# A change to a kernel

A Trainium2 kernel in raw Bass. Each change is traced through the code before it is run; then its result is given, and at the end why.

## The inputs

From the reference program:

~~~python
D_MODEL = 1024
BATCH = 1
SEQ = 256
DEPTH = 2
DEC_BATCH = 8
DEC_SEQ = 8
PAST_LEN = 2048
PAGE_SIZE = 128
MIX_WIDTH = D_MODEL
GLA_HEADS = 4
GLA_WIDTH = MIX_WIDTH // 2
GLA_DV = GLA_WIDTH // GLA_HEADS
GLA_DK = GLA_DV // 2
GLA_KW = GLA_HEADS * GLA_DK
GLA_RANK = 16
GLA_GATE_NORM = 16.0
GDN_HEADS = 4
GDN_WIDTH = MIX_WIDTH - GLA_WIDTH
GDN_DK = GDN_WIDTH // GDN_HEADS
GDN_DV = GDN_DK
CONV_W = 4
CHUNK = 64
PEER_HEADS = 8
PEER_QDIM = 256
PEER_HALF = PEER_QDIM // 2
N_KEYS = 128
N_EXPERTS = N_KEYS * N_KEYS
PEER_TOPK = 16
PEER_BLOCK = 256
PLE_DIM = 256
EPS = 1e-6
SPLIT_SIZES = (GLA_KW, GLA_KW, GLA_WIDTH, GLA_WIDTH, GLA_RANK, 3 * GDN_WIDTH, GDN_WIDTH, GDN_HEADS, GDN_HEADS)
IN_WIDTH = sum(SPLIT_SIZES)
kernel_name = 'hybrid_gla_gdn_peer_step'
~~~

The reference program's inputs, by name, type and shape:

~~~text
x_prompt: float32 [1, 256, 1024]
x_sample: float32 [8, 8, 1024]
state_gla: float32 [2, 8, 4, 64, 128]
state_gdn: float32 [2, 8, 4, 128, 128]
state_conv: float32 [2, 8, 3, 1536]
p_prompt: float32 [2, 1, 256, 256]
p_sample: float32 [2, 8, 8, 256]
norm_mix: float32 [2, 1024]
w_in: float32 [2, 1024, 3608]
w_gla_up: float32 [2, 16, 256]
b_gla_gate: float32 [2, 256]
gla_norm: float32 [2, 128]
conv_w: float32 [2, 4, 1536]
gdn_a_log: float32 [2, 4]
gdn_dt_bias: float32 [2, 4]
gdn_norm: float32 [2, 128]
w_out: float32 [2, 1024, 1024]
norm_ffn: float32 [2, 1024]
w_peer_q: float32 [2, 1024, 2048]
peer_sub_keys: float32 [2, 8, 2, 128, 128]
peer_u: float32 [2, 16384, 1024]
peer_v: float32 [2, 16384, 1024]
norm_ple: float32 [2, 1024]
w_ple_gate: float32 [2, 1024, 1024]
b_ple_gate: float32 [2, 1024]
w_ple_proj: float32 [2, 256, 1024]
norm_final: float32 [1024]
~~~

## The kernel

This version passes the check below. Parts that the changes do not touch are left out, as marked.

~~~python
from contextlib import ExitStack
import concourse.bass as bass
from concourse import mybir
F32 = mybir.dt.float32
U32 = mybir.dt.uint32
ALU = mybir.AluOpType
ACT = mybir.ActivationFunctionType
AX = mybir.AxisListType.X
P = 128
EPS = 1e-6
GATE_NORM = 16.0
LOWEST = -3.0e38
TILES = 3
# ... lines 14 to 16 left out
TOPK = 16
G = 8
WCOLS = 256
RING = 5
BANK = 512
def hybrid_trunk(nc, x_prompt, x_sample, state_gla, state_gdn, state_conv, p_prompt, p_sample,
# ... lines 23 to 26 left out
    DEPTH, NB, HG, DK, DV = state_gla.shape
    HD = state_gdn.shape[2]
    SEQ, D = x_prompt.shape[1:]
# ... lines 30 to 32 left out
    KD = D // P
    NEXP = peer_u.shape[1]
    HP, NK = peer_sub_keys.shape[1], peer_sub_keys.shape[3]
# ... lines 36 to 49 left out
    STEPS = [HP, HP, HP // 2]
    NSTEP = sum(STEPS)
# ... lines 52 to 60 left out
    with ctx:
# ... lines 62 to 64 left out
        xn = sb("xn", [P, TILES, D])
        aT = sb("aT", [P, KD, TILES * P])
        wring = sb("wring", [P, RING, KD, WCOLS])
        par_rows = sb("par_rows", [P, P])
        par = sb("par", [P, 76])
        PAR_MIX, PAR_FFN, PAR_PLE, PAR_CONV, PAR_GLA, PAR_GDN, PAR_BG = 0, 8, 16, 24, 72, 73, 74
        gain_row = sb("gain_row", [P, D])
        bias_row = gain_row[0:1, :]
# ... lines 73 to 75 left out
        ones = sb("ones", [P, P])
# ... lines 77 to 88 left out
        ssq = sb("ssq", [P, 4])
        rstd = sb("rstd", [P, 4])
# ... lines 91 to 120 left out
        def view(off, *dims, rows=P):
            n = 1
            for d in dims:
                n *= d
            assert off + n <= ARENA, (off, dims)
            v = arena[0:rows, off:off + n]
            if len(dims) == 2:
                v = v.rearrange("p (a b) -> p a b", b=dims[1])
            elif len(dims) == 3:
                v = v.rearrange("p (a b c) -> p a b c", b=dims[1], c=dims[2])
            return v
# ... lines 132 to 185 left out
        SUM_BANK = [(6, 7, 6), (7, 7, 6)]
        OUT_UNITS = [(0, m) for m in range(4)] + [(i, m) for m in range(4) for i in (1, 2)]
        LAST_UNIT = [3, 10, 11]
        MIX_BANK = (3, 7, 6)
# ... lines 190 to 195 stand in the diff
        keys_n = view(0, 2 * HP, P)
        qT = view(26112, 2, TILES * P)
        scores = view(16384, NSTEP, 2, NK)
        keysT = view(21504, 2 * HP, NK)
        diag = view(23552, G, P)
        onehot = view(24576, 2, TOPK, TOPK)
        cand = view(25088, TOPK, TOPK)
        cand2 = view(25344, TOPK * TOPK)
# ... lines 204 to 209 stand in the diff
        HEADS = [1, 2, 3, 4, 5, 6, 7, 0]
        POS = {hd: n for n, hd in enumerate(HEADS)}
        pe_beside, act_beside, dve_beside = {}, {}, {}
        for n_, hd_ in enumerate(HEADS[2:]):
            a_ = 4 * n_
# ... lines 215 to 220 left out
        for i_ in range(2):
            b_ = PER_TILE * (i_ + 1)
            dve_beside[b_] = [("add", i_)]
            act_beside[b_ + 1] = [("square", i_)]
            dve_beside[b_ + 2] = [("mean", i_)]
            act_beside[b_ + 2] = [("root", i_)]
            dve_beside[b_ + 3] = [("scale", i_)]
            pe_beside[b_ + 3, 1] = [("turn", i_)]
            act_beside[b_ + 5] = [("turn", i_)]
            for m_, at_ in enumerate((6, 7, 10, 11)):
                pe_beside[b_ + at_, 0] = [("embed", i_, m_, 0)]
# ... lines 232 to 237 stand in the diff
            return ps[:, 4 + m if i == 2 else 6 + m % 2, 0:WCOLS]
        def emb_of(i, m):
            if i == 2:
                return ps[:, 2 + m // 2, WCOLS * (m % 2):WCOLS * (m % 2 + 1)]
            return ps[:, 6 + m % 2, WCOLS:2 * WCOLS]
        def score_of(i):
            return ps[:, 2 + i // 2, 256 * (i % 2):256 * (i % 2) + 2 * NK]
        def bank(n, rows=P, cols=BANK):
            return ps[0:rows, n, 0:cols]
        def heads(n, rows=P, cols=P):
            return ps[0:rows, n, 0:NH * P].rearrange("p (a b) -> p a b", b=P)[:, :, 0:cols]
        def sem(name):
            return ctx.enter_context(nc.semaphore(name))
# ... lines 251 to 256 stand in the diff
            layer_sems.append(sem(name))
            return layer_sems[-1]
# ... lines 259 to 264 left out
        rows_loaded = lsem("rows_loaded")
# ... lines 266 to 270 left out
        par_ready = lsem("par_ready")
        pT_ready = lsem("pT_ready")
        hist_ready = lsem("hist_ready")
        sq_done = lsem("sq_done")
        var_ready = lsem("var_ready")
        std_ready = lsem("std_ready")
# ... lines 277 to 282 stand in the diff
        soft_ready = lsem("soft_ready")
        g_ready = lsem("g_ready")
# ... lines 285 to 308 left out
        tail_ready = lsem("tail_ready")
        conv_rows_ready = lsem("conv_rows_ready")
# ... lines 311 to 317 stand in the diff
        v2_T = lsem("v2_T")
        v2tok_ready = lsem("v2tok_ready")
# ... lines 320 to 367 left out
        idx_ready = lsem("idx_ready")
        x_ready = lsem("x_ready")
        u_loaded = [lsem(f"u_loaded{r}") for r in range(G)]
        v_loaded = [lsem(f"v_loaded{r}") for r in range(G)]
        u_free = lsem("u_free")
# ... lines 373 to 377 left out
        ple_mm = lsem("ple_mm")
        ple_sig = lsem("ple_sig")
        ple_done = lsem("ple_done")
        act_step = lsem("act_step")
        dve_step = lsem("dve_step")
# ... lines 383 to 388 left out
            def after(self, ins):
                self.n += 1
                ins.then_inc(self.own, 1)
            def settle(self):
                self.eng.wait_ge(self.own, self.n)
# ... lines 394 to 407 left out
        def _(sp):
            sp.dma_start(h[:, 0:2, :], xp).then_inc(x_loaded, 16)
            sp.dma_start(h[0:64, 2, :], xs).then_inc(x_loaded, 16)
            sp.dma_start(h[64:P, 2, :], xs).then_inc(x_loaded, 16)
            with sp.Fori(0, DEPTH) as layer:
# ... lines 413 to 423 left out
                sp.dma_start(ptok[:, 0:2, :], pp).then_inc(ptok_loaded, 16)
                sp.dma_start(ptok[0:64, 2, :], pz).then_inc(ptok_loaded, 16)
                sp.dma_start(ptok[64:P, 2, :], pz).then_inc(ptok_loaded, 16)
# ... lines 427 to 433 left out
                sp.dma_start(w_up[:, :], of(w_gla_up, layer)).then_inc(small_loaded, 16)
# ... lines 435 to 440 left out
                def load_block(n):
                    t, c = blocks[n]
                    if n >= B_PQ + RING:
                        sp.wait_ge(q_mm, 1 + 2 * (n - RING - B_PQ))
                    elif n >= RING:
                        sp.wait_ge(block_used, n - RING + 1)
                    sp.dma_start(wring[:, n % RING, :, :],
                                 t[bass.ds(layer, 1), :, c:c + WCOLS].rearrange(
# ... lines 449 to 451 left out
                sp.dma_start(gain_row[:, :], row(norm_ffn, layer).to_broadcast([P, D])
                             ).then_inc(rows_loaded, 16)
# ... lines 454 to 478 stand in the diff
            for t, value in ((ident, 0.0), (twin, 0.0), (ones, 1.0), (zero, 0.0), (incl64, 1.0),
                             (incl128, 1.0), (low128, 1.0), (sub16, 1.0), (incl8, 1.0), (low8, 1.0),
                             (same8, 1.0), (seqmask, 1.0), (half_of, 1.0), (reset, 1.0), (ba, 0.0), (gst, 0.0),
                             (eps, EPS), (table_base, 0.0), (hid, 0.0)):
# ... lines 483 to 513 left out
            with pool.Fori(0, DEPTH) as layer:
                pool.wait_ge(xT_done, 1)
# ... lines 516 to 587 left out
                for q4 in range(NQUAD):
                    step = q4 // 4
                    if q4 % 4 == 0:
                        pool.wait_ge(idx_ready, step + 1)
                    for n in range(Q4 * q4, Q4 * q4 + Q4):
                        at = idx_u[:, step % 3, n % TOPK:n % TOPK + 1]
                        pool.wait_ge(u_free, n + 1)
                        pool.indirect_dma_start(
                            urow[:, n % G, :], None, u_l,
                            bass.IndirectOffsetOnAxis(ap=at, axis=0)).then_inc(u_loaded[n % G], 16)
                    for n in range(Q4 * q4, Q4 * q4 + Q4):
                        at = idx_u[:, step % 3, n % TOPK:n % TOPK + 1]
                        pool.wait_ge(v_free, n + 1)
                        pool.indirect_dma_start(
                            vrow[:, n % G, :], None, v_l,
                            bass.IndirectOffsetOnAxis(ap=at, axis=0)).then_inc(v_loaded[n % G], 16)
                pool.wait_ge(u_free, G + NSTEP * TOPK)
                pool.wait_ge(v_free, G + NSTEP * TOPK)
# ... lines 606 to 621 left out
            return (0, 1, 2) if k < INNER else (0, 1)
        def evacuations(upto, who):
# ... lines 624 to 640 stand in the diff
                R = ROWS[i]
                act.wait_ge(go_mm if which == 0 else do_mm, n + 1)
                if which == 0:
                    act.wait_ge(att_ready, 3)
                act.activation(squares(which, i).rearrange("p (a b) -> p a b", b=R),
                               heads(3 + i, P, R), ACT.Square).then_inc(on_sq, 1)
            def out_log(which, n):
                i = ORDER[which][n]
                act.wait_ge(on_sum, TILES * which + n + 1)
                act.activation(squares(which, i), bank(SUM_BANK[which][n], cols=NH * ROWS[i]), ACT.Ln,
                               bias=eps[:, 0:1], scale=1.0 / P).then_inc(on_ln, 1)
            def out_inverse(which, n):
                act.wait_ge(on_ln, TILES * which + n + 1)
                v = squares(which, ORDER[which][n])
                act.activation(v, v, ACT.Exp, scale=-0.5).then_inc(on_inv, 1)
            def out_norm(which):
                for n in range(TILES):
                    out_square(which, n)
                for n in range(TILES):
                    out_log(which, n)
# ... lines 661 to 669 stand in the diff
                act.activation(pT[:, 1, :], ps[:, 6, 0:TILES * P], ACT.Copy).then_inc(pT_ready, 1)
                def conv_silu(f):
                    act.wait_ge(conv_done, f + 1)
                    act.activation(qkvc[:, f, :], qkvc[:, f, :], ACT.Silu).then_inc(qkv_act, 1)
                for n, (name, f, blk) in enumerate(units):
# ... lines 675 to 703 left out
                    if n == 5:
# ... lines 705 to 718 left out
                        act.activation(q_mid[:, :, :], q_mid[:, :, :], ACT.Ln,
                                       bias=ones[:, 0:1]).then_inc(gx_ready, 1)
                        act.activation(beta[:, :, :], ba[:, :, 0:HD], ACT.Sigmoid
                                       ).then_inc(soft_ready, 1)
                    if n == 14:
                        act.wait_ge(gst_ready, 1)
                        act.activation(eb[:, :, :], gst[:, :, :], ACT.Exp)
                        act.activation(kds[:, :, :], kds[:, :, :], ACT.Exp).then_inc(gst_exp, 1)
# ... lines 727 to 744 left out
                for m in range(5):
                    c = slice(512 * m, 512 * (m + 1))
                    act.activation(l2sq[:, c], qkvc[:, 0:2 * NH, :].rearrange("p a b -> p (a b)")[:, c],
                                   ACT.Square).then_inc(l2_sq, 1)
                for m in range(5):
                    act.wait_ge(l2_sum, m + 1)
                    act.activation(l2sq[:, 512 * m:512 * (m + 1)], bank(m % 3), ACT.Ln,
                                   bias=eps[:, 0:1]).then_inc(l2_ln, 1)
# ... lines 753 to 759 stand in the diff
                    act.activation(v2tok[0:ROWS[i], i, :], bank(i, ROWS[i]), ACT.Copy
                                   ).then_inc(v2tok_ready, 1)
                for i in range(TILES):
                    act.wait_ge(k2_T, i + 1)
                    act.activation(k2tok[0:ROWS[i], i, :], bank(i, ROWS[i]), ACT.Copy
# ... lines 765 to 769 left out
                for i in range(TILES):
                    R = ROWS[i]
                    act.wait_ge(dargs, i + 1)
                    act.activation(temp(i, 0, R)[:, :, 0:R], temp(i, 0, R)[:, :, 0:R], ACT.Exp,
                                   scale=-1.0)
# ... lines 775 to 787 left out
                for k, (to, _, _, who) in enumerate(solve):
                    for i in solve_tiles(k):
                        n += 1
                        if who == "act":
                            R = ROWS[i]
                            act.wait_ge(solve_mm, n)
                            act.activation(slot(to[i], R)[:, :, 0:R], heads(i + 3 * (k % 2), R, R),
                                           ACT.Copy).then_inc(solve_act, 1)
                for i in range(2):
                    act.wait_ge(y_mm, i + 1)
                    act.activation(temp(i, 0), heads(1), ACT.Copy).then_inc(y_out, 1)
                    if i == 0:
# ... lines 800 to 802 left out
                        act.activation(vnew(2, 64), heads(7, 64), ACT.Copy).then_inc(vs_ready, 1)
# ... lines 804 to 806 left out
                    act.activation(vnew(i), heads(2), ACT.Copy).then_inc(vn_ready, 1)
# ... lines 808 to 816 left out
                def softmax(step):
# ... lines 818 to 820 left out
                    act.activation(gexp[:, :], cv[:, :], ACT.Exp, bias=ncv[:, 0:1],
                                   accum_out=esum[:, 0:1]).then_inc(gate_exp, 1)
                def first_scores():
                    act.wait_ge(q_mm, 1)
                    act.activation(qT[:, :, 0:P], bank(4, cols=2 * P).rearrange(
                        "p (c t) -> p c t", c=2), ACT.Copy).then_inc(q_out, 1)
                    act.wait_ge(score_mm, 1)
                    act.activation(scores[:, 0:1, :, :].rearrange("p a b c -> p (a b c)"),
                                   ps[:, 4, 2 * P:2 * P + 2 * NK], ACT.Copy).then_inc(score_out, 1)
                def tile_root(i):
# ... lines 831 to 837 stand in the diff
                    act.wait_ge(xT_done, KD + i + 1)
                    for b in range(2):
                        ins = act.activation(aT[:, 4 * b:4 * b + 4, P * i:P * (i + 1)],
                                             heads(XT_BANK[i][b]), ACT.Copy)
                    ins.then_inc(aT_ready, 1)
                def gather_operand(i):
                    if i > 0:
                        act.wait_ge(u_free, G + TOPK * HP * i)
                    else:
                        act.wait_ge(score_out, 1)
                    act.activation(x_bank, xn[:, i, :], ACT.Copy).then_inc(x_ready, 1)
# ... lines 849 to 863 left out
                def score(hd):
# ... lines 865 to 870 left out
                    act.activation(scores[rows, s0:s0 + 1, :, :].rearrange(flat),
                                   score_of(2)[rows, :], ACT.Copy).then_inc(score_out, 1)
# ... lines 873 to 876 left out
                def square(i):
                    act.wait_ge(h_added, i + 1)
# ... lines 879 to 896 stand in the diff
                    if n >= 2:
                        act.wait_ge(ple_done, n - 1)
                    act.activation(sig[:, n % 2, :], gate_of(i, m), ACT.Sigmoid
                                   ).then_inc(ple_sig, 1)
                for q4 in range(NQUAD):
                    step, first = q4 // 4, Q4 * q4
                    unit = ident if step < 2 * HP else twin
                    c = slice(first % TOPK, first % TOPK + Q4)
                    act.wait_ge(u_free, G + first + Q4)
# ... lines 906 to 910 left out
                    for n in range(first, first + Q4):
                        act.wait_ge(v_free, n + 1)
                        act.activation(diag[:, n % G, :], unit[:, :], ACT.Copy,
                                       scale=wgt[:, step % 3, n % TOPK:n % TOPK + 1]
# ... lines 915 to 917 left out
                    for what, *of_ in act_beside.get(q4, ()):
                        if what == "query":
                            query(*of_)
                        elif what == "score":
                            score(*of_)
                        elif what == "square":
                            square(*of_)
                        elif what == "root":
# ... lines 926 to 961 stand in the diff
                return t[0:R, 0:R].unsqueeze(1).to_broadcast([R, NH, R])
            def per_head(t, R, n=P):
                return t.unsqueeze(2).to_broadcast([R, NH, n])
            def out_norm(which, own):
                gain = par[:, PAR_GLA + which:PAR_GLA + which + 1]
# ... lines 967 to 980 left out
            def pick_first(step, picks):
                s_ = scores[:, step, :, :]
                dve.wait_ge(score_out, 1 if step == 0 else POS[step] + 2 if step < HP else HP + 1)
# ... lines 984 to 1031 left out
            def pick_fourth_rest(step, picks):
# ... lines 1033 to 1044 left out
                if step >= 3:
                    dve.wait_ge(v_free, G + TOPK * (step - 2))
                dve.tensor_scalar(idx_u[:, step % 3, :], idx_f[:, :], table_base[:, 0:1], None,
                                  ALU.add).then_inc(idx_ready, 1)
# ... lines 1049 to 1069 left out
            def dots(q4):
                step = q4 // 4
                if q4 % PER_TILE == 0:
                    dve.wait_ge(x_ready, q4 // PER_TILE + 1)
                for n in range(Q4 * q4, Q4 * q4 + Q4):
                    k = n % TOPK
                    dve.wait_ge(u_loaded[n % G], (n // G + 1) * 16)
                    dve.tensor_tensor_reduce(
                        out=urow[:, n % G, :], in0=urow[:, n % G, :], in1=x_bank, scale=1.0,
                        scalar=0.0, op0=ALU.mult, op1=ALU.add,
                        accum_out=hid[:, step % 3, k:k + 1]).then_inc(u_free, 1)
# ... lines 1081 to 1085 left out
            def add_sum(i):
                dve.wait_ge(v_free, G + TOPK * sum(STEPS[:i + 1]))
                dve.tensor_tensor(h[:, i, :], h[:, i, :],
# ... lines 1089 to 1103 stand in the diff
                dve.wait_ge(ple_sig, n + 1)
# ... lines 1105 to 1115 stand in the diff
                for f in range(NC3):
                    ins = dve.tensor_copy(hv[:, f, :, 0:CONV_W - 1], ps[:, 4, 24 * f:24 * (f + 1)]
# ... lines 1118 to 1121 left out
                own.after(dve.tensor_tensor(ypos[:, :, :], ba[:, :, HD:2 * HD],
                                            ad[:, 1, :].unsqueeze(1).to_broadcast([P, TILES, HD]),
# ... lines 1124 to 1154 left out
                scale = float(DK) ** -0.5
# ... lines 1156 to 1206 left out
                for c in range(SEQ // GLA_CHUNK):
                    dve.wait_ge(gU_mm, c + 1)
                    at = GLA_CHUNK * (c + 1) - 1
                    for r in range(2):
                        for s_ in range(2):
# ... lines 1212 to 1215 left out
                            else:
                                ins = dve.scalar_tensor_tensor(
                                    gS[rows, r, :], gS[rows, r, :], e_all[rows, r, at:at + 1], u,
# ... lines 1219 to 1228 stand in the diff
                dve.sem_inc(qk_ready, 1)
                dve.wait_ge(gs_decayed, 1)
                gs4 = gSs[:, :, :].rearrange("p (b r) v -> p b r v", r=2)
                for n in range(8):
# ... lines 1233 to 1236 left out
                    dve.tensor_tensor(s_, s_, ps[rows, n % 3, :].rearrange("p (b v) -> p b v", b=4),
                                      ALU.add).then_inc(gs_add, 1)
# ... lines 1239 to 1303 left out
                for k, (to, _, _, who) in enumerate(solve):
                    for i in solve_tiles(k):
# ... lines 1306 to 1315 left out
                        if who == "+":
                            dve.tensor_tensor(t, src, t, ALU.add).then_inc(solve_dve, 1)
# ... lines 1318 to 1335 left out
                for n in range(12):
                    for j in (n,) if n < 5 else (5, 6, 7) if n == 5 else ():
# ... lines 1338 to 1340 left out
                        dve.tensor_tensor(s_, s_, bank(j % 3).rearrange("p (b v) -> p b v", b=4),
                                          ALU.add).then_inc(ds_add, 1)
# ... lines 1343 to 1347 left out
                    if n == LAST_UNIT[i]:
                        tile_rstd(i, i + 1, own)
                        if i == 0:
                            dve.wait_ge(rows_loaded, 16)
                        dve.scalar_tensor_tensor(xn[:, i, :], h[:, i, :], rstd[:, i:i + 1],
                                                 gain_row[:, :], ALU.mult, ALU.mult
                                                 ).then_inc(xn_ready, 1)
# ... lines 1355 to 1358 left out
                    if n == 6:
                        dve.sem_inc(u_free, G)
# ... lines 1361 to 1366 left out
                for q4 in range(NQUAD):
# ... lines 1368 to 1372 left out
                    if step < NSTEP:
                        pick_part(step, part, True, picks)
                    for what, i, *of_ in dve_beside.get(q4, ()):
                        if what == "add":
                            add_sum(i)
                        elif what == "mean":
# ... lines 1379 to 1417 stand in the diff
                                       xn[:, i, P * k:P * (k + 1)], ident[:, :])
                ins.then_inc(xT_done, 1)
            def arrived(n):
                pe.wait_ge(w_loaded[n % RING], 16 * (n // RING + 1))
            def product(out, n, c, cols, moving):
                for k in range(KD):
                    ins = mm(out, wring[:, n % RING, k, c:c + cols], moving(k), k == 0, k == KD - 1)
                return ins
            def out_sum(which, n):
                i = ORDER[which][n]
                pe.wait_ge(on_sq, TILES * which + n + 1)
                before = SUM_BANK[which][:n]
                if SUM_BANK[which][n] in before:
                    pe.wait_ge(on_ln, TILES * which + before.index(SUM_BANK[which][n]) + 1)
# ... lines 1432 to 1437 stand in the diff
                transpose_rows()
                pe.wait_ge(ptok_loaded, 48)
# ... lines 1440 to 1522 left out
                def l2_sums(pieces):
                    for m in pieces:
                        pe.wait_ge(l2_sq, m + 1)
                        if m >= 3:
                            pe.wait_ge(l2_ln, m - 2)
# ... lines 1528 to 1561 left out
                pe.wait_ge(l2_ln, 5)
# ... lines 1563 to 1714 left out
                for n in range(12):
# ... lines 1716 to 1746 left out
                        ins.then_inc(key_T, 1)
                    if n == 6:
# ... lines 1749 to 1758 stand in the diff
                        ins.then_inc(q_mm, 1)
                        pe.wait_ge(q_out, 1)
                        for c in range(2):
                            ins = mm(ps[:, 4, P * (2 + c):P * (3 + c)], qT[:, c, 0:P],
                                     keysT[:, c, :])
                        ins.then_inc(score_mm, 1)
# ... lines 1765 to 1773 stand in the diff
                        arrived(blk)
                    if part == 0 and POS[hd] > 0:
                        pe.wait_ge(q_out, 1 + 2 * (POS[hd] - 1) + c + 1)
                    for k in range(4 * part, 4 * part + 4):
                        ins = mm(ps[:, 6 + c, t0:NT], wring[:, blk % RING, k, P * c:P * (c + 1)],
                                 aT[:, k, t0:NT], k == 0, k == KD - 1)
                    if part == 1:
                        ins.then_inc(q_mm, 1)
                def score(hd):
                    pe.wait_ge(q_out, 1 + 2 * POS[hd] + 2)
                    pe.wait_ge(score_out, POS[hd] + 1)
                    for i in range(1 if hd == 0 else 0, TILES):
                        for c in range(2):
                            ins = mm(score_of(i)[:, P * c:P * (c + 1)],
                                     qT[:, c, P * i:P * (i + 1)], keysT[:, 2 * hd + c, :])
                    ins.then_inc(score_mm, 1)
                for hd in HEADS[:2]:
                    for c in range(2):
                        query(hd, c, 0)
# ... lines 1793 to 1824 stand in the diff
                           w_proj[:, k, WCOLS * m:WCOLS * (m + 1)], k == 0, k == KP - 1)
                def add_rows(first):
                    tile = first // (TOPK * HP)
                    for n in (first, first + 1):
                        pe.wait_ge(v_loaded[n % G], (n // G + 1) * 16)
                        pe.wait_ge(diag_ready, n + 1)
                        for m in range(2):
                            ins = mm(bank(ACC_BANK[tile] + m), diag[:, n % G, :],
# ... lines 1833 to 1835 left out
                for q4 in range(NQUAD):
                    if q4 == PER_TILE:
                        pe.wait_ge(score_out, HP + 1)
                    elif q4 == 2 * PER_TILE:
                        pe.wait_ge(h_added, 1)
                    for part in range(2):
                        add_rows(Q4 * q4 + 2 * part)
                        for what, *of_ in pe_beside.get((q4, part), ()):
                            if what == "query":
                                query(*of_)
                            elif what == "score":
                                score(*of_)
                            elif what == "turn":
                                turn(*of_)
                            else:
                                embed(*of_)
                    if q4 == NQUAD - 3:
# ... lines 1853 to 1858 stand in the diff
                    embed(2, m, 1)
                meet(pe, layer)
_INS = ["x_prompt", "x_sample", "state_gla", "state_gdn", "state_conv", "p_prompt", "p_sample",
        "norm_mix", "w_in", "w_gla_up", "b_gla_gate", "gla_norm", "conv_w", "gdn_a_log",
        "gdn_dt_bias", "gdn_norm", "w_out", "norm_ffn", "w_peer_q", "peer_sub_keys", "peer_u",
        "peer_v", "norm_ple", "w_ple_gate", "b_ple_gate", "w_ple_proj", "norm_final"]
# ... lines 1865 to 1892 left out
~~~

## The check

Each version is built for the chip and then run in the instruction-level simulator with its race detector on. The run must end, and the outputs must be finite and agree with the reference within bounds. A version can fail by a data race, a semaphore race, a deadlock, NaN or inf, wrong values, a read of memory that it has not written, or a refusal by the build. The simulator fills memory that was never written with NaN and refuses most reads of bytes that still belong to an earlier tile. The race detector takes semaphore waits and drains, with what follows from them, as order. Queue order serves between TensorE's matmuls and transposes, except in the row-tile case below; on another engine it does not order a compute instruction's write after an earlier compute instruction's read, whatever the distance. It also counts as data races, when nothing orders them, two engines on one PSUM bank and 32-partition quadrant, reads included; two matmuls from different row tiles of one tiling mode into one bank and quadrant; and two Pool instructions in which different Q7 cores both read or both write the same 16 partitions, the cores being counted from each operand's start partition. A wait on an engine's compute instruction covers its earlier compute instructions. Most reads of SBUF or PSUM bytes last written under another tensor's name are refused, padding included.

## Change 1, to the kernel above

~~~diff
--- before.py
+++ after.py
@@ -190,6 +190,7 @@
         KEY_BANK = (4, 0, 1, 2)
         XT_BANK = [(2, 4), (0, 1), (2, 3)]
         ACC_BANK = (0, 2, 0)
+        TURN_BANK = (6, 6, 0)
         oall = aT
         urow = view(0, G, D)
         vrow = view(G * D, G, D)
@@ -204,6 +205,7 @@
         s_cut = view(25856, 2, NK)
         w_proj = view(26880, KP, D)
         sig = view(26112, 2, WCOLS)
+        fin_row = view(16384, D)
         Q4 = 4
         NQUAD = NSTEP * TOPK // Q4
         PER_TILE = HP * TOPK // Q4
@@ -232,6 +234,11 @@
                 pe_beside[b_ + at_, 1] = [("embed", i_, m_, 1)]
                 act_beside[b_ + at_ + 2] = [("embed", i_, m_)]
                 dve_beside[b_ + at_ + 3] = [("embed", i_, m_)]
+        n_ = PER_TILE + 16
+        act_beside[n_] = [("next_square", 0)]
+        dve_beside[n_ + 1] = [("next_mean", 0)]
+        act_beside[n_ + 1] = [("next_root", 0)]
+        dve_beside[n_ + 2] = [("next_scale", 0)]
         ps = ctx.enter_context(nc.psum_tensor("ps", [P, 8, BANK], F32))
         x_bank = ps[:, 4:6, :].rearrange("p a b -> p (a b)")
         def gate_of(i, m):
@@ -251,6 +258,7 @@
         x_loaded, const_ready, layer_done, cleared = map(
             sem, ("x_loaded", "const_ready", "layer_done", "cleared"))
         y_stored = sem("y_stored")
+        start_norm = sem("start_norm")
         pool_made, met = map(sem, ("pool_made", "met"))
         layer_sems = []
         def lsem(name):
@@ -277,6 +285,7 @@
         xn_ready = lsem("xn_ready")
         xT_done = lsem("xT_done")
         aT_ready = lsem("aT_ready")
+        aT_half = lsem("aT_half")
         unit_mm = lsem("unit_mm")
         unit_out = lsem("unit_out")
         y_in = lsem("y_in")
@@ -311,7 +320,6 @@
         l2_sq = lsem("l2_sq")
         l2_sum = lsem("l2_sum")
         l2_ln = lsem("l2_ln")
-        l2_inv = lsem("l2_inv")
         qk_ready = lsem("qk_ready")
         k2_T = lsem("k2_T")
         k2tok_ready = lsem("k2tok_ready")
@@ -454,25 +462,29 @@
                 for n in range(RING, B_PQ + 2 * RING):
                     load_block(n)
                 sp.wait_ge(mix_add, 12)
-                sp.wait_ge(xn_ready, 2 * TILES)
+                sp.wait_ge(xn_ready, TILES)
                 sp.dma_start(bias_row, row(b_ple_gate, layer)).then_inc(rows_loaded, 16)
                 sp.dma_start(w_proj[:, :, :], w_ple_proj[bass.ds(layer, 1), :, :].rearrange(
                     "o (k p) n -> p (o k) n", p=P)).then_inc(wproj_loaded, 16)
                 for n in range(B_PQ + 2 * RING, len(blocks)):
                     load_block(n)
+                sp.wait_ge(idx_ready, HP)
+                sp.wait_ge(ple_mm, 1)
+                sp.dma_start(fin_row, norm_final.rearrange("(o d) -> o d", o=1).to_broadcast([P, D])
+                             ).then_inc(rows_loaded, 16)
                 sp.drain().then_inc(layer_done, 1)
                 sp.wait_ge(layer_done, (layer + 1) * 5)
                 sp.sem_inc(met, 1)
                 sp.sem_clear(range(first, last + 1))
                 sp.drain().then_inc(cleared, 1)
-            sp.dma_start(gain_row[:, :], norm_final.rearrange("(o d) -> o d", o=1).to_broadcast([P, D])
-                         ).then_inc(rows_loaded, 16)
+            yp = y_prompt.rearrange("o (i p) d -> p (o i) d", p=P)
+            for i in range(2):
+                sp.wait_ge(xn_ready, i + 1)
+                sp.dma_start(yp[:, i, :], xn[:, i, :]).then_inc(y_stored, 16)
             sp.wait_ge(xn_ready, 3)
-            sp.dma_start(y_prompt.rearrange("o (i p) d -> p (o i) d", p=P), xn[:, 0:2, :]
-                         ).then_inc(y_stored, 16)
             sp.dma_start(y_sample.rearrange("b t d -> (b t) d"), xn[0:64, 2, :]
                          ).then_inc(y_stored, 16)
-            sp.wait_ge(y_stored, 32)
+            sp.wait_ge(y_stored, 48)
         @block.gpsimd
         def _(pool):
             made = Steps(pool, pool_made)
@@ -624,17 +636,12 @@
             return sum(len(solve_tiles(k)) for k in range(upto) if (solve[k][3] == "act") == (who == "act"))
         @block.scalar
         def _(act):
-            def norm(own):
-                for i in range(TILES):
-                    act.activation(xn[:, i, :], h[:, i, :], ACT.Square,
-                                   accum_out=ssq[:, i:i + 1]).then_inc(sq_done, 1)
-                act.wait_ge(var_ready, 1)
-                act.activation(rstd[:, 0:3], ssq[:, 0:3], ACT.Sqrt).then_inc(std_ready, 1)
+            def gained():
                 act.wait_ge(par_ready, 1)
-                for k in range(KD):
+                for k in range(0, KD, 2):
                     act.wait_ge(xT_done, k + 1)
                     g0 = PAR_MIX + k
-                    act.activation(aT[:, k, :], ps[:, k % 2, 0:TILES * P], ACT.Copy,
+                    act.activation(aT[:, k, :], ps[:, k % 4, 0:TILES * P], ACT.Copy,
                                    scale=par[:, g0:g0 + 1]).then_inc(aT_ready, 1)
             def out_square(which, n):
                 i = ORDER[which][n]
@@ -661,9 +668,14 @@
                 for n in range(TILES):
                     out_inverse(which, n)
             act.wait_ge(x_loaded, 48)
+            for i in range(TILES):
+                act.activation(xn[:, i, :], h[:, i, :], ACT.Square,
+                               accum_out=ssq[:, i:i + 1]).then_inc(start_norm, 1)
+            act.wait_ge(start_norm, 4)
+            act.activation(rstd[:, 0:3], ssq[:, 0:3], ACT.Sqrt).then_inc(start_norm, 1)
             with act.Fori(0, DEPTH) as layer:
                 own = Steps(act, act_step)
-                norm(own)
+                gained()
                 act.wait_ge(const_ready, 1)
                 act.wait_ge(first_T, 2)
                 act.activation(pT[:, 0, :], ps[:, 5, 0:TILES * P], ACT.Copy)
@@ -753,7 +765,7 @@
                 act.wait_ge(l2_ln, 5)
                 for s_ in range(2):
                     v = l2sq[:, NH * NT * s_:NH * NT * (s_ + 1)]
-                    act.activation(v, v, ACT.Exp, scale=-0.5).then_inc(l2_inv, 1)
+                    act.activation(v, v, ACT.Exp, scale=-0.5).then_inc(l2_ln, 1)
                 out_norm(0)
                 for i in range(TILES):
                     act.wait_ge(v2_T, i + 1)
@@ -831,7 +843,7 @@
                     act.wait_ge(mix_add, LAST_UNIT[i] + 1)
                     act.activation(xn[:, i, :], h[:, i, :], ACT.Square,
                                    accum_out=ssq[:, i:i + 1]).then_inc(sq_done, 1)
-                    act.wait_ge(var_ready, i + 2)
+                    act.wait_ge(var_ready, i + 1)
                     act.activation(rstd[:, i:i + 1], ssq[:, i:i + 1], ACT.Sqrt
                                    ).then_inc(std_ready, 1)
                 def tile_T(i):
@@ -879,18 +891,25 @@
                     act.activation(xn[:, i, :], h[:, i, :], ACT.Square,
                                    accum_out=ssq[:, i:i + 1]).then_inc(sq_done, 1)
                 def root(i):
-                    act.wait_ge(var_ready, 4 + i + 1)
+                    act.wait_ge(var_ready, TILES + 2 * i + 1)
                     act.activation(rstd[:, i:i + 1], ssq[:, i:i + 1], ACT.Sqrt
                                    ).then_inc(std_ready, 1)
                 def turn(i):
                     act.wait_ge(xT_done, KD + 3 + i + 1)
-                    for k in range(KD):
+                    for k in range(4 if i == 2 else KD):
                         g0 = PAR_PLE + k
                         ins = act.activation(
-                            aT[:, k, P * i:P * (i + 1)],
-                            ps[:, 6 + k // 4, P * (k % 4):P * (k % 4 + 1)], ACT.Copy,
-                            scale=par[:, g0:g0 + 1])
+                            aT[:, k, P * i:P * (i + 1)], heads(TURN_BANK[i] + k // 4)[:, k % 4, :],
+                            ACT.Copy, scale=par[:, g0:g0 + 1])
                     ins.then_inc(aT_ready, 1)
+                def next_square(i):
+                    act.wait_ge(ple_done, 4 * (i + 1))
+                    act.activation(xn[:, i, :], h[:, i, :], ACT.Square,
+                                   accum_out=ssq[:, i:i + 1]).then_inc(sq_done, 1)
+                def next_root(i):
+                    act.wait_ge(var_ready, TILES + 2 * i + 2)
+                    act.activation(rstd[:, i:i + 1], ssq[:, i:i + 1], ACT.Sqrt
+                                   ).then_inc(std_ready, 1)
                 def embed(i, m):
                     n = 4 * i + m
                     act.wait_ge(ple_mm, n + 1)
@@ -926,36 +945,36 @@
                             root(*of_)
                         elif what == "turn":
                             turn(*of_)
+                        elif what == "next_square":
+                            next_square(*of_)
+                        elif what == "next_root":
+                            next_root(*of_)
                         else:
                             embed(*of_)
+                next_square(1)
+                next_root(1)
                 square(2)
                 root(2)
                 turn(2)
                 for m in range(4):
                     embed(2, m)
+                next_square(2)
+                next_root(2)
                 meet(act, layer)
-            for i in range(TILES):
-                act.activation(xn[:, i, :], h[:, i, :], ACT.Square,
-                               accum_out=ssq[:, i:i + 1]).then_inc(sq_done, 1)
-            act.wait_ge(var_ready, 1)
-            act.activation(rstd[:, 0:3], ssq[:, 0:3], ACT.Sqrt).then_inc(std_ready, 1)
         @block.vector
         def _(dve):
-            def norm(own):
-                dve.wait_ge(sq_done, TILES)
-                dve.tensor_scalar(ssq[:, 0:3], ssq[:, 0:3], 1.0 / D, EPS, ALU.mult, ALU.add
-                                  ).then_inc(var_ready, 1)
-                dve.wait_ge(std_ready, 1)
-                own.after(dve.reciprocal(rstd[:, 0:3], rstd[:, 0:3]))
-                own.settle()
-                for i in range(TILES):
-                    dve.tensor_scalar(xn[:, i, :], h[:, i, :], rstd[:, i:i + 1], None, ALU.mult
-                                      ).then_inc(xn_ready, 1)
+            def gained():
+                dve.wait_ge(par_ready, 1)
+                for k in range(1, KD, 2):
+                    dve.wait_ge(xT_done, k + 1)
+                    g0 = PAR_MIX + k
+                    dve.tensor_scalar(aT[:, k, :], ps[:, k % 4, 0:TILES * P], par[:, g0:g0 + 1],
+                                      None, ALU.mult).then_inc(aT_half, 1)
             def tile_rstd(i, before, own):
-                dve.wait_ge(sq_done, before + 3)
+                dve.wait_ge(sq_done, before)
                 dve.tensor_scalar(ssq[:, i:i + 1], ssq[:, i:i + 1], 1.0 / D, EPS, ALU.mult,
                                   ALU.add).then_inc(var_ready, 1)
-                dve.wait_ge(std_ready, before + 1)
+                dve.wait_ge(std_ready, before)
                 own.after(dve.reciprocal(rstd[:, i:i + 1], rstd[:, i:i + 1]))
                 own.settle()
             def over_heads(t, R):
@@ -1089,15 +1108,32 @@
                                   ps[:, ACC_BANK[i]:ACC_BANK[i] + 2, :].rearrange("p a b -> p (a b)"),
                                   ALU.add).then_inc(h_added, 1)
             def mean(i):
-                dve.wait_ge(sq_done, TILES + i + 4)
+                dve.wait_ge(sq_done, TILES + 2 * i + 1)
                 dve.tensor_scalar(ssq[:, i:i + 1], ssq[:, i:i + 1], 1.0 / D, EPS, ALU.mult,
                                   ALU.add).then_inc(var_ready, 1)
             def rescale(i, own):
-                dve.wait_ge(std_ready, TILES + i + 2)
+                dve.wait_ge(std_ready, TILES + 2 * i + 1)
                 own.after(dve.reciprocal(rstd[:, i:i + 1], rstd[:, i:i + 1]))
                 own.settle()
                 dve.tensor_scalar(xn[:, i, :], h[:, i, :], rstd[:, i:i + 1], None, ALU.mult
                                   ).then_inc(xn_ready, 1)
+            def next_mean(i):
+                dve.wait_ge(sq_done, TILES + 2 * i + 2)
+                dve.tensor_scalar(ssq[:, i:i + 1], ssq[:, i:i + 1], 1.0 / D, EPS, ALU.mult,
+                                  ALU.add).then_inc(var_ready, 1)
+            def next_scale(i, own):
+                dve.wait_ge(std_ready, TILES + 2 * i + 2)
+                own.after(dve.reciprocal(rstd[:, i:i + 1], rstd[:, i:i + 1]))
+                own.settle()
+                dve.tensor_scalar(xn[:, i, :], h[:, i, :], rstd[:, i:i + 1], None, ALU.mult)
+            def turn_half():
+                dve.wait_ge(xT_done, KD + 2 * TILES)
+                for k in range(4, KD):
+                    g0 = PAR_PLE + k
+                    ins = dve.tensor_scalar(
+                        aT[:, k, P * 2:P * 3], heads(TURN_BANK[2] + k // 4)[:, k % 4, :],
+                        par[:, g0:g0 + 1], None, ALU.mult)
+                ins.then_inc(aT_half, 1)
             def embed(i, m, own):
                 n = 4 * i + m
                 t, g_ = h[:, i, WCOLS * m:WCOLS * (m + 1)], sig[:, n % 2, :]
@@ -1105,11 +1141,20 @@
                 own.after(dve.tensor_tensor(g_, g_, emb_of(i, m), ALU.mult))
                 own.settle()
                 dve.tensor_tensor(t, t, g_, ALU.add).then_inc(ple_done, 1)
+            dve.wait_ge(start_norm, 3)
+            dve.tensor_scalar(ssq[:, 0:3], ssq[:, 0:3], 1.0 / D, EPS, ALU.mult, ALU.add
+                              ).then_inc(start_norm, 1)
+            dve.wait_ge(start_norm, 5)
+            dve.reciprocal(rstd[:, 0:3], rstd[:, 0:3]).then_inc(start_norm, 1)
+            dve.wait_ge(start_norm, 6)
+            for i in range(TILES):
+                dve.tensor_scalar(xn[:, i, :], h[:, i, :], rstd[:, i:i + 1], None, ALU.mult
+                                  ).then_inc(start_norm, 1)
             with dve.Fori(0, DEPTH) as layer:
                 own, picks = Steps(dve, dve_step), Steps(dve, pick_step)
                 dve.wait_ge(first_T, 1)
                 dve.tensor_copy(par[:, :], ps[:, 7, 0:76]).then_inc(par_ready, 1)
-                norm(own)
+                gained()
                 dve.wait_ge(const_ready, 1)
                 dve.wait_ge(first_T, 3)
                 hv = halo[:, :, :].rearrange("p f (b t) -> p f b t", b=NB)
@@ -1219,10 +1264,10 @@
                                     ALU.mult, ALU.add)
                     ins.then_inc(gS_ready, 1)
                 inv = l2sq[:, :].rearrange("p (a b) -> p a b", b=NT)
-                dve.wait_ge(l2_inv, 1)
+                dve.wait_ge(l2_ln, 6)
                 dve.scalar_tensor_tensor(qkvc[:, 0:NH, :], qkvc[:, 0:NH, :], float(P) ** -0.5,
                                          inv[:, 0:NH, :], ALU.mult, ALU.mult)
-                dve.wait_ge(l2_inv, 2)
+                dve.wait_ge(l2_ln, 7)
                 own.after(dve.tensor_tensor(qkvc[:, NH:2 * NH, :], qkvc[:, NH:2 * NH, :],
                                             inv[:, NH:2 * NH, :], ALU.mult))
                 own.settle()
@@ -1379,39 +1424,41 @@
                             mean(i)
                         elif what == "scale":
                             rescale(i, own)
+                        elif what == "next_mean":
+                            next_mean(i)
+                        elif what == "next_scale":
+                            next_scale(i, own)
                         else:
                             embed(i, *of_, own)
+                next_mean(1)
+                next_scale(1, own)
                 add_sum(2)
                 mean(2)
                 rescale(2, own)
+                turn_half()
                 for m in range(4):
                     embed(2, m, own)
+                next_mean(2)
+                next_scale(2, own)
+                dve.wait_ge(rows_loaded, 48)
                 dve.tensor_scalar(table_base[:, :], table_base[:, :], float(NEXP), None, ALU.add)
                 meet(dve, layer)
-            dve.wait_ge(sq_done, 3)
-            dve.tensor_scalar(ssq[:, 0:3], ssq[:, 0:3], 1.0 / D, EPS, ALU.mult, ALU.add
-                              ).then_inc(var_ready, 1)
-            dve.wait_ge(std_ready, 1)
-            dve.wait_ge(rows_loaded, 16)
-            dve.reciprocal(rstd[:, 0:3], rstd[:, 0:3]).then_inc(dve_step, 1)
-            dve.wait_ge(dve_step, 1)
             for i in range(TILES):
-                dve.scalar_tensor_tensor(xn[:, i, :], h[:, i, :], rstd[:, i:i + 1], gain_row[:, :],
-                                         ALU.mult, ALU.mult).then_inc(xn_ready, 1)
+                dve.tensor_tensor(xn[:, i, :], xn[:, i, :], fin_row, ALU.mult).then_inc(xn_ready, 1)
         @block.tensor
         def _(pe):
             def mm(out, lhsT, rhs, start=True, stop=True):
                 return pe.matmul(out, lhsT, rhs, start=start, stop=stop, skip_group_check=True)
             def transpose_rows():
-                pe.wait_ge(xn_ready, TILES)
                 for k in range(KD):
-                    if k >= 2:
-                        pe.wait_ge(aT_ready, k - 1)
+                    if k >= 4:
+                        pe.wait_ge(aT_half if k % 2 else aT_ready, k // 2 - 1)
                     for i in range(TILES):
-                        ins = pe.transpose(ps[:, k % 2, P * i:P * (i + 1)],
+                        ins = pe.transpose(ps[:, k % 4, P * i:P * (i + 1)],
                                            xn[:, i, P * k:P * (k + 1)], ident[:, :])
                     ins.then_inc(xT_done, 1)
-                pe.wait_ge(aT_ready, KD)
+                pe.wait_ge(aT_ready, KD // 2)
+                pe.wait_ge(aT_half, KD // 2)
             def transpose_tile(i, banks):
                 for k in range(KD):
                     ins = pe.transpose(heads(banks[k // 4])[:, k % 4, :],
@@ -1432,6 +1479,7 @@
                 mm(bank(SUM_BANK[which][n], cols=NH * ROWS[i]), ones[:, :], squares(which, i)
                    ).then_inc(on_sum, 1)
             pe.wait_ge(const_ready, 1)
+            pe.wait_ge(start_norm, 9)
             with pe.Fori(0, DEPTH) as layer:
                 pe.wait_ge(par_loaded, 7 * 16)
                 pe.transpose(ps[:, 7, 0:76], par_rows[0:76, :], ident[0:76, 0:76]).then_inc(first_T, 1)
@@ -1749,10 +1797,10 @@
                         pe.sem_inc(v_free, G)
                         pe.wait_ge(ds_add, 8)
                         pe.wait_ge(key_out, 1)
-                        pe.wait_ge(xn_ready, TILES + 1)
+                        pe.wait_ge(xn_ready, 1)
                         transpose_tile(0, XT_BANK[0])
                         arrived(B_PQ)
-                        pe.wait_ge(aT_ready, KD + 1)
+                        pe.wait_ge(aT_ready, KD // 2 + 1)
                         for c in range(2):
                             ins = product(ps[:, 4, P * c:P * (c + 1)], B_PQ, P * c, P,
                                           lambda k: aT[:, k, 0:P])
@@ -1765,9 +1813,9 @@
                 pe.wait_ge(score_out, 1)
                 pe.wait_ge(key_out, 4)
                 for i in (1, 2):
-                    pe.wait_ge(xn_ready, TILES + i + 1)
+                    pe.wait_ge(xn_ready, i + 1)
                     transpose_tile(i, XT_BANK[i])
-                pe.wait_ge(aT_ready, KD + 3)
+                pe.wait_ge(aT_ready, KD // 2 + 3)
                 def query(hd, c, part):
                     blk, t0 = B_PQ + 1 + POS[hd], P if hd == 0 else 0
                     if part == 0 and c == 0:
@@ -1793,32 +1841,36 @@
                         query(hd, c, 1)
                     score(hd)
                 def turn(i):
-                    pe.wait_ge(xn_ready, 2 * TILES + i + 1)
+                    pe.wait_ge(xn_ready, TILES + i + 1)
                     if i > 0:
                         pe.wait_ge(ple_done, 4 * i)
                     else:
                         pe.wait_ge(q_out, 1 + 2 * HP)
-                    transpose_tile(i, (6, 7))
+                    transpose_tile(i, (TURN_BANK[i], TURN_BANK[i] + 1))
                 def embed(i, m, part):
                     n, blk = 4 * i + m, B_PLE + m
                     if part == 0:
                         if i == 0:
                             arrived(blk)
                         if m == 0:
-                            pe.wait_ge(aT_ready, KD + 3 + i + 1)
+                            pe.wait_ge(aT_ready, KD // 2 + 3 + i + 1)
+                        if n == 0:
                             pe.wait_ge(wproj_loaded, 16)
                             pe.wait_ge(rows_loaded, 32)
                         if i < 2:
                             if n >= 2:
                                 pe.wait_ge(ple_done, n - 1)
                             project(i, m)
-                        mm(gate_of(i, m), ones[0:1, :], bias_row[:, WCOLS * m:WCOLS * (m + 1)],
-                           True, False)
+                            offset(i, m)
+                        elif m == 0:
+                            pe.wait_ge(aT_half, KD // 2 + 1)
                     for k in range(2) if part == 0 else range(2, KD):
                         ins = mm(gate_of(i, m), aT[:, k, P * i:P * (i + 1)],
                                  wring[:, blk % RING, k, :], False, k == KD - 1)
                     if part == 1:
                         ins.then_inc(ple_mm, 1)
+                def offset(i, m):
+                    mm(gate_of(i, m), ones[0:1, :], bias_row[:, WCOLS * m:WCOLS * (m + 1)], True, False)
                 def project(i, m):
                     for k in range(KP):
                         mm(emb_of(i, m), pT[:, k, P * i:P * (i + 1)],
@@ -1853,6 +1905,10 @@
                         pe.wait_ge(h_added, 2)
                         for m in range(4):
                             project(2, m)
+                pe.wait_ge(u_free, G + NSTEP * TOPK)
+                pe.wait_ge(ple_done, 8)
+                for m in range(4):
+                    offset(2, m)
                 turn(2)
                 for m in range(4):
                     embed(2, m, 0)
~~~

### Trace

1. Hunks in order.
- `TURN_BANK = (6, 6, 0)`.
- `fin_row`, arena 16384..17407.
- `next_*` entries at quads 48 to 50.
- `start_norm` and `aT_half` added, `l2_inv` dropped.
- SP: `xn_ready` count lowered, `fin_row` load on `rows_loaded`, three stores.
- ACT: `gained` (even k, bank `k % 4`), first norm before the loop, `l2_ln`, `var_ready` counts, `turn` halved for tile 2, `next_square`/`next_root`, final norm removed.
- DVE: `gained` (odd k), counts, `next_mean`, `next_scale`, `turn_half`, start norm, `l2_ln`, new tail, final multiply.
- PE: four banks in `transpose_rows`, `start_norm` 9, counts, `TURN_BANK`, `offset` split out and hoisted for tile 2.

Numbers: KD = 8, HP = 8, NSTEP = 20, PER_TILE = 32, NQUAD = 80.

2. `start_norm`. Can two different increments meet one wait? Three ACT squares give 1 to 3. DVE waits 3 and gives 4. ACT waits 4 and its Sqrt gives 5. DVE waits 5, gives 6, waits 6, gives 7 to 9. PE waits 9. Each producer is blocked until the previous value stands, so every value has one source. DVE's write of `xn` follows the squares through the wait for 3.

3. Removed waits. `pe.wait_ge(xn_ready, TILES)` leaves `transpose_rows`. Layer 0 is covered by `start_norm` 9. Layer 1 reads `xn` written by `next_scale`, whose last instruction has no increment, so the order comes from `meet`, whose body is left out. The removed wait also placed PE behind the copy of bank 7 into `par`; both `gained` wait `par_ready`, and PE waits on both before it goes on.

4. `transpose_rows`. k = 0..3 fill banks 0..3. ACT reads 0 and 2, DVE reads 1 and 3. The Trainium skill (PSUM — Partial Sum Buffer) counts two engines on one bank and quadrant as a collision, reads included; here the banks differ. Reuse: k = 4 waits `aT_ready` 1 (k = 0, bank 0), k = 5 `aT_half` 1 (k = 1), k = 6 `aT_ready` 2 (k = 2), k = 7 `aT_half` 2 (k = 3). Both closing waits are 4, the number of copies per engine. The DVE `tensor_scalar` has one PSUM tensor input and an fp32 pointer scalar in SBUF, which is legal.

5. Norm counters per layer. ACT's order is `tile_root` 0..2 (1, 2, 3), `square(0)` 4, `next_square(0)` 5, `square(1)` 6, `next_square(1)` 7, `square(2)` 8, `next_square(2)` 9. `mean` waits `TILES + 2 * i + 1` = 4, 6, 8 and `next_mean` 5, 7, 9. `var_ready` and `std_ready` advance in the same order with the same formulas. `xn_ready` takes 1..3 from the FFN norm and 4..6 from `rescale`; PE waits 1, 2, 3, then 4, 5, 6, and SP waits 3. `aT_ready` is 4, then 5..7 from `tile_T`, then 8..10 from `turn`, against PE's 5, 7 and 8, 9, 10. `turn_half` waits `xT_done` 14 = 8 + 3 + 3 and raises `aT_half` to 5, the value `embed(2, 0, 0)` wants. All counts agree.

6. Can the new beside entries block? Tile 0 embeds on DVE at quads 41, 42, 45, 46, so `ple_done` 4 is produced before ACT quad 48 asks for it. DVE quad 49 needs the square of ACT quad 48, ACT quad 49 needs DVE quad 49's mean, DVE quad 50 needs that root: each wait points at the same or an earlier quad of the other engine, at an entry that precedes any wait back. Printed keys cover 32..46 and 64..78, so 48..50 overwrite none. `ple_done` 8 comes at DVE quad 78, ahead of `next_square(1)` and PE's tail. In the tail DVE's `next_mean(1)` needs only ACT's first tail instruction, and `square(2)` then waits `h_added` 3 from `add_sum(2)`, which follows `next_scale(1)`. No cycle.

7. Overwrites by `next_*`. `next_square(i)` writes `xn[:, i]` and `ssq[:, i]`. PE's transposes read `xn[:, i]` earlier; ACT's `turn(i)` waited `xT_done` for them. `root(i)` read `ssq` on the same engine, which queue order does not cover; the chain `std_ready`, `rescale`, `embed`, `ple_done` 4(i+1) does, and the same wait covers the writes of `h`. `next_root` overwrites `rstd` after `var_ready` from `next_mean`, a DVE instruction later than `rescale`'s read. `own.settle()` separates the reciprocal from its use.

8. `fin_row` overlays `scores` steps 0..3 (256 elements per step). Is a step still live? `idx_ready` 8 comes from DVE's pick of step 7, and covers its earlier reads of steps 0..3. ACT's writes of those steps precede the picks through `score_out`. The late `score(0)` starts at tile 1 on PE, and `first_scores` is the printed writer of step 0; the destination lines of `score` are left out. The bytes are written and read as `arena`.

9. `rows_loaded`. The Trainium skill (DMA: Bandwidth & Descriptors) warns that two DMAs in flight on one semaphore can fill each other's count. `bias_row` is issued after `xn_ready` 3, past DVE's wait for 16. `fin_row` is issued after `ple_mm` 1, which lies behind PE's wait for 32 at n = 0. DVE waits 48 before `meet`, so the load has landed before the clear and before the next layer reuses the arena.

10. Tile 2 in PSUM. `offset(2, m)` writes banks 4..7. Banks 4 and 5 are `x_bank`, read by `dots` until `u_free` = 8 + 320, the value waited. Banks 6 and 7 hold tile 1's gate and embedding, released by `ple_done` 8, which follows `ple_sig`. `turn(2)` writes banks 0 and 1, the accumulator of tile 2; `xn_ready` 6 follows `add_sum(2)`. ACT then reads bank 0, DVE bank 1. Do the biases survive? Each `offset` starts its own bank, the transposes touch only 0 and 1, and `embed` continues with `start` False on set bits, so it adds. The four `offset` matmuls all start at partition 0, one row tile. `turn_half` writes `aT[:, 4:8, 256:384]` after `xT_done` 14, later than PE's query reads.

11. `l2_ln`. ACT alone increments: five Ln, its own wait for 5, then 6 and 7. PE's waits of at most 5 and DVE's 6 and 7 each name one instruction.

12. End of kernel. `xn` holds `h * rstd` for three tiles; times `fin_row` it is the final norm. Increments 1..3 after the clear gate three stores, 48 on `y_stored`. Semaphores grow by one net; the total cannot be formed from the printed lines. SBUF does not grow.

13. Weighing. No printed line gives a race, a stale count or a cycle. Open points are the left-out `meet` and the semaphore total. The riskiest new access is the `fin_row` DMA over `scores`, closed by `sp.wait_ge(idx_ready, HP)` before it and `dve.wait_ge(rows_loaded, 48)` after it. The version should pass.

Verdict before the run: it passes the check (chance of passing: 77 in 100).

### Result

The version passed the check. It also gave the right result on a Trainium2 chip.

## Why change 1 passed

A near version failed with a data race:

~~~text
PsumBankConflict: PSUM bank conflict (core 0): Activation READ(ps) and the earlier DVE READ(ps) both use PSUM bank 0, partitions 0-31, and nothing orders them: the earlier instruction is DVE instruction #1609 and engine Activation is only synchronized with DVE instructions through #1607.
Prior Instruction I-6815 : DVE TensorScalarPtr out=[dt.float32@aT_set+1408:[[3072, 128], [1, 128]]] in=[dt.float32@ps_set+384:[[4096, 128], [1, 128]], dt.float32@par_set+19:[[76, 128], [1, 1]]] op0=AluOpType.mult reverse0=False op1=AluOpType.bypass reverse1=False apply_transpose=False is_tensor_scalar_addr=False is_scalar_tensor_tensor=False is_tensor_tensor_scan=False negate_second_output=False 
[cut]
~~~

From that version to this one:

~~~diff
--- before.py
+++ after.py
@@ -897,5 +897,5 @@
                 def turn(i):
                     act.wait_ge(xT_done, KD + 3 + i + 1)
-                    for k in range(0, KD, 2 if i == 2 else 1):
+                    for k in range(4 if i == 2 else KD):
                         g0 = PAR_PLE + k
                         ins = act.activation(
@@ -1129,5 +1129,5 @@
             def turn_half():
                 dve.wait_ge(xT_done, KD + 2 * TILES)
-                for k in range(1, KD, 2):
+                for k in range(4, KD):
                     g0 = PAR_PLE + k
                     ins = dve.tensor_scalar(
~~~

The most fragile place is the evacuation of tile 2's transposes, now shared by two engines. `transpose_tile` puts slice k in bank `TURN_BANK[2] + k // 4`: k = 0..3 in bank 0, k = 4..7 in bank 1. ACT's `turn(2)` and DVE's `turn_half` both wait for `xT_done` 14, and no printed wait orders one against the other. The deciding rule, in the message and in the Trainium skill (PSUM — Partial Sum Buffer) alike: two engines may not use one bank and quadrant unordered, reads and disjoint columns included.

`range(4 if i == 2 else KD)` keeps ACT on bank 0, and `range(4, KD)` keeps DVE on bank 1.

The near version split by parity, `range(0, KD, 2 if i == 2 else 1)` against `range(1, KD, 2)`, so both engines read both banks. The message's DVE instruction I-6815 is `turn_half` at k = 3: `aT_set+1408` = 3 × 384 + 256, `ps_set+384` is slot 3 of bank 0, `par_set+19` = `PAR_PLE` + 3. The Activation read is not printed; it is likely `turn(2)` at k = 0 or 2. That version on a chip: not run.

The parity split in `gained` holds because `k % 4` gives even and odd k different banks.

The trace in hindsight. Step 10 decided it: "ACT then reads bank 0, DVE bank 1", under the collision rule cited in step 4. Step 13 ranked the `fin_row` DMA as riskiest; the near version's run points to the bank split instead. Step 3 rested on the left-out `meet`, as did step 12's counts after the clear; step 6 on the left-out beside keys and DVE's quad body; step 8 on the left-out destinations of `score` and the pick code. The pass settles both open points of step 13: the semaphore total built, and the race detector accepted layer 1's read of `xn` after `next_scale`.

To carry over. When a PSUM evacuation is divided between ScalarE and VectorE with no wait between them, map each engine's loop indices to bank numbers and check that no bank and quadrant is shared. A parity split is safe for `k % 4` banking and collides for `k // 4` banking.
